# A change to a kernel

A Trainium2 kernel in Tile. Each change is traced through the code before it is run; then its result is given, and at the end why.

## The inputs

From the reference program:

~~~python
D_MODEL = 2048
BATCH = 1
SEQ = 256
DEPTH = 1
MIX_WIDTH = D_MODEL
HEAD_DIM = 128
DSWA_HEADS = (MIX_WIDTH // 2) // HEAD_DIM
DSWA_CONFIGS = ((128, 1), (512, 4), (2048, 16))
ROT_DIM = HEAD_DIM // 4
ROPE_THETA = 500000.0
MLA_HEADS = (MIX_WIDTH // 2) // HEAD_DIM
Q_LORA_RANK = 512
KV_LORA_RANK = 512
QK_NOPE_DIM = 128
QK_ROPE_DIM = 64
V_HEAD_DIM = 128
D_FF = 4 * D_MODEL
Q_BLOCK = 128
NORM_EPS = 1e-6
NEG_INF = -1e30
A_WIDTH = DSWA_HEADS * HEAD_DIM
IN_SPLITS = (A_WIDTH, 2 * A_WIDTH, 3 * A_WIDTH,
             3 * A_WIDTH + Q_LORA_RANK,
             3 * A_WIDTH + Q_LORA_RANK + KV_LORA_RANK)
IN_COLS = 3 * A_WIDTH + Q_LORA_RANK + KV_LORA_RANK + QK_ROPE_DIM
OUT_ROWS = DSWA_HEADS * HEAD_DIM + MLA_HEADS * V_HEAD_DIM
kernel_name = "hybrid_dilated_swa_mla_sandwich"
_drawn_inputs = setup_inputs
def setup_inputs(seed: int = 0) -> dict:
    key = jax.random.key(seed)
    ks = jax.random.split(key, 16)
    f32 = jnp.float32
    def w(k, shape, fan_in):
        return jax.random.normal(k, shape, f32) * (fan_in ** -0.5)
    def gain(k, n):
        return 1.0 + 0.05 * jax.random.normal(k, (DEPTH, n), f32)
    x = jax.random.normal(ks[0], (BATCH, SEQ, D_MODEL), f32)
    offset = jax.random.randint(ks[1], (BATCH, 1), 0, 2048, dtype=jnp.int32)
    positions = offset + jnp.arange(SEQ, dtype=jnp.int32)[None, :]
    return {
        "x": x,
        "positions": positions,
        "norm_attn_pre": gain(ks[2], D_MODEL),
        "norm_attn_post": gain(ks[3], D_MODEL),
        "w_in": w(ks[4], (DEPTH, D_MODEL, IN_COLS), D_MODEL),
        "q_latent_norm": gain(ks[5], Q_LORA_RANK),
        "kv_latent_norm": gain(ks[6], KV_LORA_RANK),
        "w_uq": w(ks[7], (DEPTH, Q_LORA_RANK, MLA_HEADS * (QK_NOPE_DIM + QK_ROPE_DIM)), Q_LORA_RANK),
        "w_ukv": w(ks[8], (DEPTH, KV_LORA_RANK, MLA_HEADS * (QK_NOPE_DIM + V_HEAD_DIM)), KV_LORA_RANK),
        "w_out": w(ks[9], (DEPTH, OUT_ROWS, D_MODEL), OUT_ROWS),
        "norm_mlp_pre": gain(ks[10], D_MODEL),
        "norm_mlp_post": gain(ks[11], D_MODEL),
        "w_up": w(ks[12], (DEPTH, D_MODEL, D_FF), D_MODEL),
        "w_down": w(ks[13], (DEPTH, D_FF, D_MODEL), D_FF),
    }
def setup_inputs(seed=0):
    import zlib
    import numpy as np
    out = dict(_drawn_inputs(seed))
    spreads = {}
    factors = {}
    for name, (base, spread) in spreads.items():
        noise = np.random.default_rng([zlib.crc32(name.encode()), seed]).standard_normal(out[name].shape)
        drawn = base * np.exp(spread * noise) if base else spread * noise
        out[name] = __import__('jax').numpy.asarray(drawn.astype(out[name].dtype))
    for name, factor in factors.items():
        out[name] = (out[name] * factor).astype(out[name].dtype)
    return out
~~~

## The kernel

This version passes the check below. Parts that the changes do not touch are left out, as marked.

~~~python
import numpy as np
import concourse.bass as bass
import concourse.tile as tile
from concourse import mybir
from concourse.masks import make_identity
F32 = mybir.dt.float32
F32R = mybir.dt.float32r
I32 = mybir.dt.int32
BF16 = mybir.dt.bfloat16
AF = mybir.ActivationFunctionType
OP = mybir.AluOpType
PSUM = bass.MemoryType.PSUM
P = 128
D = 2048
S = 256
NB = S // P
KD = D // P
HA = 8
HB = 8
NOPE = 128
RB = 64
RA = 32
QR = 512
KVR = 512
FF = 4 * D
EPS = 1e-6
THETA = 500000.0
CONFIGS = ((128, 1), (512, 4), (2048, 16))
NEG = -1e30
SCALE_A = 128.0 ** -0.5
SCALE_B = float((NOPE + RB)) ** -0.5
CW = 1024
MAGIC = 1.5 * 2.0 ** 23
PI_LO = 3.1415925
# ... lines 35 to 37 left out
def shape_constants(order):
    fa = (THETA ** (-np.arange(0, RA, 2, dtype=np.float64) / RA)).astype(np.float32)
    fb = (THETA ** (-np.arange(0, RB, 2, dtype=np.float64) / RB)).astype(np.float32)
    freq = np.concatenate([-fa, fa, -fb, fb, fa, fa, fb, fb])
    i = np.arange(P)[:, None] + P
    j = np.arange(2 * P)[None, :]
    dist = i - j
    count = np.zeros((P, 2 * P))
    for window, dil in CONFIGS:
        count += (dist >= 0) & (dist <= window) & (dist % dil == 0)
    bias_a = np.where(count > 0, np.log(np.maximum(count, 1)) / SCALE_A, NEG)
    bias_b = np.where(dist >= 0, 0.0, NEG)
    bias_a, bias_b = [m[order[:P]][:, order] for m in (bias_a, bias_b)]
    out = np.concatenate([np.broadcast_to(freq, (P, 192)), bias_a, bias_b], axis=1)
    return np.ascontiguousarray(out.astype(np.float32))
RAW_BUFS, W_BUFS, W_AHEAD, AHEAD_NORM = 5, 8, 6, 4
APART = (5, 7)
FINE = 6
X_PIECES = ((2, 1, 1), (3, 2, 2), (5, 4, 3), (8, 7, 3), (11, 10, 3), (14, 13, 3))
N_WARM = 8
B_ORDER = ("k0", "qr", "q0", "v0", "k1", "q1", "v1")
N_WORK = (4, 8)
D_TRIP, D_TURNS = (1.0, 6.0, 7.0), (3.5, 3.0)
OUT_PIECES = ((0, 0, 512), (1, 0, 512), (2, 0, 512), (3, 0, 256), (3, 256, 256))
DA = (3.0, 0.5, 3.0, 3.0, 4.0, 3.0, 0.5)
DB = (1.0, 0.5, 2.0, 3.0, 3.0, 2.0)
D_PAIR, D_KR = 3.5, 6.0
D_LOADED, D_LATENT = (13.0, 9.0), 3.0
D_X0, D_X, D_SS, D_TAB = 8.0, 3.0, 3.0, (14.0, 20.0)
D_NORM, D_HT, D_SECOND = 4.5, 1.5, 4.0
UP_STEP = 2.4
D_BACK, D_TURN, D_NEG, D_LO, D_ADD = 12.0, 8.0, 9.0, 2.0, 26.0
SUMS_AHEAD = 2
UP_PAIRS = [(), *[("ab", "ab2", "ab"), ("ab2", "ab", "ab2")] * 2, ("ab", "ab2", "ab"), ("ab2", "ab", "raw"),
            ("ab", "raw", "raw")]
def up_steps(first, *groups):
    steps = [("k", k) for k in first]
    for i, ks in enumerate(groups):
        steps += [("w", i)] + [("k", k) for k in ks]
    return steps
THREE = up_steps(range(6, 11), (11, 12), (13,), (14, 15))
UP_STEPS = [up_steps(range(16))] + [THREE] * 7
ST = 10 * 256
N_SEVEN = [sum(w == "w" for w, _ in steps) for steps in UP_STEPS]
DOWN_SEVEN = ((7, 9, 11, 13, 15, 19, 21, 23, 27, 29), range(3, 28, 2))
AWAY = range(3, 12, 2)
LATE = 10
SHARED = [k for k in DOWN_SEVEN[0] if k in DOWN_SEVEN[1]]
GT = FF // 512
DOWN_STEPS = [[s for kp in range(2 * GT)
               for s in ([("w", kp)] if kp in ws else [("k", 2 * kp), ("k", 2 * kp + 1)])] for ws in DOWN_SEVEN]
MM = 512 / 2400 + 0.0025
TR = 0.109
class Flow:
    def __init__(self):
        self.clock = 0.0
        self.chains = []
    def start(self, gen, delay=0.0):
        c = [self.clock + delay, gen]
        self.chains.append(c)
        return c
    def spend(self, us):
        self.clock += us
    def pump(self):
        while self.chains:
            c = min(self.chains, key=lambda c: c[0])
            if c[0] > self.clock:
                return
            self._step(c)
    def _step(self, c):
        try:
            c[0] = self.clock + next(c[1])
        except StopIteration:
            self.chains.remove(c)
    def until(self, reached):
        while not reached():
            c = min(self.chains, key=lambda c: c[0])
            self.clock = max(self.clock, c[0])
            self._step(c)
    def finish(self, *chains):
        self.until(lambda: not any(c in self.chains for c in chains))
class Weights:
    def __init__(self, nc, pool, split, bufs, ahead):
        self.nc, self.pool, self.split_fn = nc, pool, split
        self.bufs, self.limit, self.ahead = bufs, bufs, ahead
        self.specs, self.tiles, self.done = [], [], []
        self.first, self.after = {}, {}
    def plan(self, *spec):
        self.specs.append(spec)
        self.done.append(False)
        return len(self.specs) - 1
    def load(self, src, w, name):
        raw = self.pool.tile([P, CW], F32, tag="raw", bufs=RAW_BUFS, name=name)
        out = raw[:, :w]
        if len(src.shape) == 3:
            out = out.rearrange("p (k n) -> p k n", k=src.shape[1])
        self.nc.sync.dma_start(out=out, in_=src)
        return raw
    def emit(self, upto):
        upto = min(upto, self.done.index(False) + self.limit, len(self.specs))
        while len(self.tiles) < upto:
# ... lines 139 to 141 left out
            for f in self.first.pop(i, ()):
                f()
            if not make:
                src, nk, n, g = (*spec, None)[:4]
                w = nk * n
                raw = self.load(src if len(src.shape) == 3 else src.rearrange("(k p) n -> p k n", p=P), w, f"raw{i}")
                for f in self.after.pop(i, ()):
                    f()
            hi = self.pool.tile([P, CW], F32R, tag="hi", bufs=self.bufs, name=f"hi{i}")
            lo = self.pool.tile([P, CW], F32R, tag="lo", bufs=self.bufs, name=f"lo{i}")
# ... lines 152 to 155 left out
            def v(t):
                return t[:, :w].rearrange("p (k n) -> p k n", k=nk)
# ... lines 158 to 161 left out
    def get(self, i):
        self.emit(i + 1 + self.ahead)
        return self.tiles[i]
    def free(self, i):
        self.done[i] = True
class Chunk:
    def __init__(self, weights, src, c0, n, kpts, cuts=None, plan=True):
        self.n, self.cuts = n, cuts or [(0, n)]
        self.weights, self.src, self.c0, self.kpts = weights, src, c0, kpts
        self.tiles = []
        self.nk = sum(kpts)
        if plan:
            self.plan(len(kpts))
    def plan(self, n):
        for kp in self.kpts[len(self.tiles):len(self.tiles) + n]:
            k = sum(self.kpts[:len(self.tiles)])
            src = self.src[k * P:(k + kp) * P, self.c0:self.c0 + self.n]
            self.tiles.append((self.weights.plan(src, kp, self.n), k, kp))
class TwoChunk(Chunk):
    def __init__(self, weights, src, c0s):
        self.n, self.cuts, self.nk, self.tiles = 1024, [(0, 512), (512, 512)], KD, []
        two = src[:, c0s[0]:c0s[0] + 2048].rearrange("r (c n) -> r c n", c=2)[:, :, :512]
        for k in range(KD):
            rows = two[k * P:(k + 1) * P]
            if k == 0:
                self.split = [weights.plan(rows[:, c, :], 1, 512) for c in range(2)]
                self.tiles.append((self.split, k, 1))
            else:
                self.tiles.append((weights.plan(rows, 1, 1024), k, 1))
def layer(nc, tc, io):
    flow = Flow()
    def pool(name, side, **kw):
        return tc.alloc_tile_pool(name=name, bufs=1, side=side, **kw)
    con = pool("con", "left")
    spare_con = con.tile([P, 32], F32, name="spare_con")
    wp = pool("wp", "left")
    ps = tc.alloc_tile_pool(name="ps", bufs=1, space=PSUM)
    dram = tc.alloc_tile_pool(name="dram", bufs=1, space=bass.MemoryType.DRAM)
    turn = {}
    def bank(i, name):
        return ps.tile([P, 512], F32, tag=f"bank{i}", bufs=1, name=name)
    def next_bank(first, n, name):
        k = turn[first] = turn.get(first, -1) + 1
        return bank(first + k % n, name)
    def acc_bank(name):
        return next_bank(0, 4, name)
    def tp_bank(name):
        return next_bank(4, 2, name)
    def at_bank(name):
        return next_bank(6, 2, name)
    def mm(out, a, b, start, stop, cost=MM):
        nc.tensor.matmul(out, a, b, start=start, stop=stop)
        flow.spend(cost)
    def transpose(out, a):
        nc.tensor.transpose(out, a, ident)
        flow.spend(TR)
    def split(hi, lo, src, g=None):
        if g is not None:
            return split_gain(hi, lo, src, g)
        nc.scalar.activation(hi, src, AF.Copy)
        nc.vector.tensor_tensor(out=lo, in0=src, in1=hi.bitcast(F32), op=OP.subtract)
    def split_gain(hi, lo, src, g):
        nc.scalar.activation(hi, src, AF.Copy, scale=g)
        nc.vector.scalar_tensor_tensor(
            out=lo, in0=src, scalar=g, in1=hi.bitcast(F32), op0=OP.mult, op1=OP.subtract)
    def tok(t, k, b):
        return t[:, k, b * P:(b + 1) * P]
    weights = Weights(nc, wp, split, W_BUFS, W_AHEAD)
    gcol = con.tile([P, 8 + KD], F32, name="gcol")
    w_in, K2 = io["w_in"], [2] * (KD // 2)
    ch_a = {}
    for half in range(2):
        if not half:
            ch_a[0, "qk"] = TwoChunk(weights, w_in, (0, 1024))
        for i, nm in enumerate("qkv"):
            if half or nm == "v":
                ch_a[half, nm] = Chunk(weights, w_in, i * 1024 + half * 512, 512, K2)
    ch_ckv = Chunk(weights, w_in, 3 * 1024 + QR, KVR + RB, [1] * KD, [(0, 288), (288, 288)])
    ch_cq = Chunk(weights, w_in, 3 * 1024, QR, K2)
    ch_b = []
    for what in B_ORDER:
        first = {"q": 0, "k": 0, "v": HB * NOPE}[what[0]] + 512 * (2 if what == "qr" else int(what[1]))
        ch_b.append((what, Chunk(weights, io["w_uq" if what[0] == "q" else "w_ukv"], first, 512, [2, 2])))
    ch_o = [Chunk(weights, io["w_out"], n * 512, 512, K2, plan=False) for n in range(4)]
    for n, m in ((0, 4), (1, 4), (0, 2), (1, 2), (0, 2), (1, 2), (2, 8), (3, 8)):
        ch_o[n].plan(m)
    def up_weight(j, k):
        return io["w_up"][k * P:(k + 1) * P, j * CW:(j + 1) * CW]
    late = {}
    def seven(load, targets):
        st, tt, H = {}, nc.vector.tensor_tensor, 512
        def fetch():
            ab = st["ab"] = load()
            st["a"], st["b"] = [ab[:, :CW], ab[:, CW:]] if not isinstance(ab, list) else ab
        def sums():
            ab, a, b = st["ab"], st["a"], st["b"]
            t, u = st["t"], st["u"] = targets()
            if not isinstance(ab, list):
                two = [x.rearrange("p (k n) -> p k n", n=H) for x in (t, ab)]
                tt(out=two[0], in0=two[1][:, 0:2, :], in1=two[1][:, 1:4:2, :], op=OP.add)
            else:
                for x, o in ((a, 0), (b, H)):
                    tt(out=t[:, o:o + H], in0=a[:, o:o + H], in1=x[:, H:], op=OP.add)
            tt(out=u[:, :H], in0=t[:, :H], in1=b[:, H:], op=OP.add)
            tt(out=u[:, H:], in0=u[:, :H], in1=b[:, :H], op=OP.add)
        def b11(hi, lo):
            split(hi[:, :H], lo[:, :H], st["a"][:, :H])
        return (fetch, sums), [b11] + [lambda hi, lo, n=n: split(hi, lo, st[n]) for n in "but"]
    def load_two(raw, queue, src):
        queue.dma_start(out=raw.rearrange("p (k n) -> p k n", k=2), in_=src.rearrange("(k p) n -> p k n", p=P))
        return raw
    def seven_up(j, kp):
        def load():
            if UP_PAIRS[j][kp] == "raw":
                return [weights.load(up_weight(j, 2 * kp + i), CW, f"raw_w{j}_{kp}{i}") for i in range(2)]
            return load_two(late[UP_PAIRS[j][kp]], nc.gpsimd if (j, kp) > (1, 0) else nc.sync,
                            io["w_up"][2 * kp * P:(2 * kp + 2) * P, j * CW:(j + 1) * CW])
        return seven(load, lambda: [late["up"].tile([P, CW], F32, tag="T", bufs=2, name=f"{n}{j}_{kp}") for n in "tu"])
    def down_sums(c, kp):
        q = late["st"][:, 2 * CW:2 * CW + 512]
        k = 2 * (kp % 2)
        four_sums(q, uT[kp // 2][:, k:k + 2, :].rearrange("p k s -> p (k s)"))
        left[c, kp] = q
    def down_parts(c, kp):
        st = dpl["dp"].tile([P, CW], F32R, tag="s", bufs=2, name=f"s{c}_{kp}")
        return st, [[st[:, w * 512 + i * P:w * 512 + (i + 1) * P] for w in range(2)] for i in range(4)]
    def down_split(c, kp):
        q = left[c, kp]
        st, left[c, kp] = down_parts(c, kp)
        split(st[:, :512], st[:, 512:], q)
        skeep[kp] = st
    def down_back(c, kp):
        st, left[c, kp] = down_parts(c, kp)
        nc.gpsimd.dma_start(out=st.bitcast(F32), in_=skeep[kp])
    def plan_seven(fetch_sums, fs, after, more=(), late_sums=0, last=()):
        at = max(len(weights.specs) - SUMS_AHEAD, after)
        fetch, sums = fetch_sums
        for n, f in (*more, (0, fetch), (-late_sums, sums), *((0, f) for f in last)):
            weights.first.setdefault(at - n, []).append(f)
        return [weights.plan(f) for f in fs], len(weights.specs)
    wide_u, after = [], 0
# ... lines 303 to 310 left out
    def down_weight(c, k):
        return io["w_down"][k * P:(k + 1) * P, c * CW:(c + 1) * CW]
    def seven_down(c, kp):
        def load():
            n = DOWN_SEVEN[c].index(kp)
            raw = dpl["ab"]
            if n % 2:
                raw = late["u01" if c else "c"]
            return load_two(raw, nc.gpsimd if c or n > 1 else nc.sync, io["w_down"][2 * kp * P:(2 * kp + 2) * P, c * CW:(c + 1) * CW])
        return seven(load, lambda: [late["st"][:, i * CW:(i + 1) * CW] for i in range(2)])
# ... lines 321 to 331 left out
    def in_order(n, apart=(0, 0)):
        f, l = apart[0], n - apart[1]
        return ([(t, b) for b in range(NB) for t in range(f)] + [(t, b) for t in range(f, l) for b in range(NB)]
                + [(t, b) for b in range(NB) for t in range(l, n)])
    def proj(aT, chs, name, order=None, need=None, bank_of=None):
        accs = [[[(bank_of or acc_bank)(f"acc_{name}_{c}_{b}_{i}") for i in range(len(ch.cuts))] for b in range(NB)]
                for c, ch in enumerate(chs)]
        order = order or [(0, t, b) for t, b in in_order(len(chs[0].tiles))]
        left = {(c, b): len(ch.tiles) for c, ch in enumerate(chs) for b in range(NB)}
        uses = {}
        for c, t, b in order:
            ch = chs[c]
            i, k0, kp = ch.tiles[t]
            ws = [weights.get(x) for x in (i if isinstance(i, list) else [i])]
            i = i if isinstance(i, list) else [i]
            if need:
                need(k0 + kp - 1, b)
            if i[0] < FINE:
                hl = [(0, 0), (1, 0)], [(0, 1)]
            else:
                hl = [(0, 0), (0, 1), (1, 0)],
            for g, passes in enumerate(hl):
                for kk in range(kp):
                    k = k0 + kk
                    for j, (o, m) in enumerate(ch.cuts):
                        wt, o = (ws[j], 0) if len(ws) > 1 else (ws[0], o)
                        for p, (x, w) in enumerate(passes):
                            mm(accs[c][b][j][:, :m], tok(aT[x], k, b), wt[w][:, kk, o:o + m],
                               k == 0 and g == 0 and p == 0,
                               k == ch.nk - 1 and g == len(hl) - 1 and p == len(passes) - 1, MM * m / 512)
                    flow.pump()
            left[c, b] -= 1
            for x in i:
                uses[x] = uses.get(x, 0) + 1
                if uses[x] == NB:
                    weights.free(x)
            if not left[c, b]:
                yield c, b, accs[c][b]
    def rstd_of(ss, n, width, name, by=None):
        t = con.tile([P, n], F32, tag="rs_t", bufs=2, name=f"t_{name}")
        r = con.tile([P, n], F32, name=f"rstd_{name}")
        s, e = by or (1.0 / width, EPS)
        nc.vector.tensor_scalar(t, ss, s, e, op0=OP.mult, op1=OP.add)
        nc.gpsimd.tensor_tensor(out=r, in0=t, in1=neg_half.to_broadcast([P, n]), op=OP.pow)
        return r
# ... lines 377 to 379 left out
    mixT = [mix.tile([P, HA + HB, S], F32R, name=f"mixT_{w}") for w in ("hi", "lo")]
    mix.tile([P, 64], F32, name="mix_pad")
    xT = [pa.tile([P, KD, S], F32R, name=f"xT_{w}") for w in ("hi", "lo")]
    pa.tile([P, 96], F32, name="pa_pad")
    neg_half = con.tile([P, 1], F32, name="neg_half")
    nc.gpsimd.memset(neg_half, -0.5)
    ident = con.tile([P, P], F32, name="ident")
    make_identity(nc, ident)
    warm = con.tile([P, 1], F32, name="warm")
    if N_WARM:
        zero = mix.tile([P, 512], BF16, name="zero")
# ... lines 391 to 394 left out
    def x_load(k0, nk):
        raw = wp.tile([P, CW], F32, tag="raw", bufs=RAW_BUFS, name=f"xraw{k0}")
        v = raw[:, :nk * (S + 1)].rearrange("p (k s) -> p k s", k=nk)
        nc.sync.dma_start(out=v, in_=io["xt"][k0 * P:(k0 + nk) * P, :].rearrange("(k p) s -> p k s", p=P))
        return v
    def x_piece(k0, nk):
        v = x_load(k0, nk)
        for kk in range(nk):
            k = k0 + kk
            split_gain(xT[0][:, k, :], xT[1][:, k, :], v[:, kk, :S], v[:, kk, S:S + 1])
# ... lines 405 to 408 left out
    def x_first():
        nc.vector.tensor_scalar_mul(xT[0][:, 0, :], x0[:, :S], x0[:, S:])
        nc.vector.scalar_tensor_tensor(out=xT[1][:, 0, :], in0=x0[:, :S], scalar=x0[:, S:],
                                       in1=xT[0][:, 0, :].bitcast(F32), op0=OP.mult, op1=OP.subtract)
    weights.after[0] = [x_first]
    weights.emit(2)
    xs = []
    cst = mix.tile([P, 704], F32, name="cst")
    freq, bias_a, bias_b = cst[:, 0:192], cst[:, 192:448], cst[:, 448:704]
    pos_i = con.tile([P, NB], I32, name="pos_i")
    trig = mix.tile([P, 2, NB, 96], F32, name="trig")
    ss0 = con.tile([P, NB], F32, name="ss0")
    ss0h = con.tile([P, NB, 2], F32, name="ss0h")
    rstd0 = []
    def prelude():
        yield D_X0
        nc.scalar.dma_start(out=gcol, in_=io["gains"])
        xh = [[pa.tile([P, NB + 1, 512], F32, tag="qk"[b], name=f"xh{b}").rearrange("p b n -> p (b n)")[:, :CW],
               pa.tile([P, CW], F32, name=f"xh{b}b")] for b in range(NB)]
# ... lines 428 to 433 left out
        for b in range(NB):
            for pc in range(2):
                junk = pa.tile([P, 1024], BF16, tag="v", name=f"junk0_{b}{pc}")
# ... lines 437 to 440 left out
    def tables():
# ... lines 442 to 445 left out
        pos_f = con.tile([P, NB], F32, name="pos_f")
        nc.vector.tensor_copy(pos_f, pos_i)
        ang = pa.tile([P, 2, NB, 96], F32, tag="s", bufs=N_WORK[0], name="ang")
        kk_ = pa.tile([P, 2, NB, 96], F32, tag="s", bufs=N_WORK[0], name="kk_")
# ... lines 450 to 462 left out
    def rope(tmp_pool, dst, src, half, nh, first, name):
        w = 2 * half
        def table(i, lo, hi):
            return trig[:, i, :, first + lo:first + hi].unsqueeze(2).to_broadcast([P, NB, nh, hi - lo])
        t1 = tmp_pool.tile([P, NB, nh, w], F32, tag="rp1", bufs=1, name=f"rp1_{name}")
        t2 = tmp_pool.tile([P, NB, nh, w], F32, tag="rp2", bufs=1, name=f"rp2_{name}")
        nc.vector.tensor_tensor(out=t1, in0=src, in1=table(1, 0, w), op=OP.mult)
        nc.vector.tensor_tensor(out=t2[:, :, :, :half], in0=src[:, :, :, half:], in1=table(0, 0, half), op=OP.mult)
        nc.vector.tensor_tensor(out=t2[:, :, :, half:], in0=src[:, :, :, :half], in1=table(0, half, w), op=OP.mult)
        nc.vector.tensor_tensor(out=dst, in0=t1, in1=t2, op=OP.add)
    def softmax_pv(wk, dl, sc, bias, scale, v, head, name, need=lambda: True):
        n = N_WORK[wk is not pa]
        s = wk.tile([P, 384], F32, tag="s", bufs=n, name=f"s_{name}")
        pT = wk.tile([P, 384], F32, tag="pT", bufs=n, name=f"pT_{name}")
        st = wk.tile([P, 8], F32, tag="st", bufs=n, name=f"st_{name}")
        e = pT.rearrange("p (a k c) -> p k a c", a=4, k=3)
        spans = ((0, 1, bias[:, 128:256]), (1, 3, bias))
        for i, (f, l, m) in enumerate(spans):
            c = slice(f * P, l * P)
            nc.vector.tensor_tensor_reduce(
                out=s[:, c], in0=sc[:, c], in1=m, op0=OP.add, op1=OP.max, scale=1.0,
                scalar=-3e38, accum_out=st[:, i:i + 1])
        if isinstance(scale, float):
            scales = [scale] * 2
            nc.vector.tensor_scalar_mul(st[:, 2:4], st[:, 0:2], -scale)
        else:
            scales = [scale[:, 0, b:b + 1] for b in range(NB)]
            nc.vector.tensor_tensor(out=st[:, 2:4], in0=st[:, 0:2], in1=scale[:, 1, :], op=OP.mult)
        yield dl[2]
        for i, (f, l, m) in enumerate(spans):
            nc.scalar.activation(e[:, f:l], s[:, f * P:l * P].rearrange("p (k a c) -> p k a c", a=4, c=32),
                                 AF.Exp, bias=st[:, 2 + i:3 + i], scale=scales[i], accum_out=st[:, 4 + i:5 + i])
        yield dl[3]
        nc.vector.reciprocal(st[:, 6:8], st[:, 4:6])
        for i, (f, l, m) in enumerate(spans):
            nc.vector.tensor_scalar_mul(e[:, f:l], e[:, f:l], st[:, 6 + i:7 + i])
        yield D_TRIP[0]
        keep = dram.tile([P, 384], F32, name=f"keep_{name}")
        nc.gpsimd.dma_start(out=keep.rearrange("(a t) (q x) -> (t q) a x", a=4, q=4),
                            in_=pT.rearrange("m (a x) -> m a x", a=4))
        yield D_TRIP[1]
        nc.gpsimd.dma_start(out=s, in_=keep)
        yield D_TRIP[2]
        nc.vector.transpose(pT.rearrange("p (k q t) -> p k q t", k=3, q=4),
                            s.rearrange("p (q k c) -> p k q c", q=4, k=3))
        yield dl[5]
        while not need():
            yield 0.5
        o = at_bank(f"o_{name}")
        mm(o[:, :S], v[0], pT[:, :S], True, False, 2 * MM)
        mm(o[:, P:S], v[1], pT[:, S:384], False, True, MM)
        hi, lo = [t[:, head, :].rearrange("p (b t q) -> p b t q", b=NB, q=4) for t in mixT]
        split(hi, lo, o[:, :S].rearrange("p (b q t) -> p b t q", b=NB, q=4))
    def heads_a(qkv, half, hs, after, delay):
        while any(c in flow.chains for c in after):
            yield 0.5
# ... lines 519 to 529 left out
    def evac_a(t, accs, nm, half):
        while pre in flow.chains:
# ... lines 532 to 538 left out
        while tab in flow.chains:
# ... lines 540 to 544 left out
        keeps = [dram.tile([P, 512], F32, name=f"keep{nm}{half}{b}") for b in range(NB)]
        yield 2.0
        for b in range(NB):
            nc.gpsimd.dma_start(out=keeps[b].rearrange("(a t) (q c) -> (t q) a c", a=4, q=4),
                                in_=t[:, b + 1, :].rearrange("m (a c) -> m a c", a=4))
        yield 5.0
        for b in range(NB):
            nc.gpsimd.dma_start(out=t[:, b + 1, :], in_=keeps[b])
        yield D_LOADED[half]
        for b in range(NB):
# ... lines 555 to 560 left out
    for half in range(2):
        qkv = {}
        for nms in (("qk", "v") if not half else "qkv"):
            accs = [acc for _, _, acc in proj(xT, [ch_a[half, nms]], f"{nms}{half}",
                                              bank_of=at_bank if (half, nms) == (0, "v") else None)]
            for i, nm in enumerate(nms):
                if half and nm == "v":
                    flow.finish(*heads)
                if not half and nm != "v":
                    t = early.tile([P, NB + 1, 512], F32, name=f"{nm}_{half}")
                else:
                    t = pa.tile([P, NB + (nm != "v"), 512], F32, tag=nm, name=f"{nm}_{half}")
                qkv[nm] = t
                evacs.append(flow.start(evac_a(t, [[acc[i]] for acc in accs], nm, half)))
            flow.pump()
        flow.finish(*heads)
        heads = [flow.start(heads_a(qkv, half, (h,), evacs, 2.5 + h * D_TURNS[0]), 2.0) for h in range(4)]
    early.release()
    lat = pool("lat", "left")
    ckv = lat.tile([P, NB, KVR + RB], F32, name="ckv")
    cq = lat.tile([P, NB, QR], F32, tag="cq", name="cq")
    ss1 = con.tile([P, 2, NB], F32, name="ss1")
    latT = {"kv": [t[:, HA + 4:, :] for t in mixT]}
    def latent(c, i, n, pl):
        for b in range(NB):
            junk = pl.tile([P, 512], BF16, tag="junk", bufs=1, name=f"junk_{n}{b}")
            nc.scalar.activation(junk, c[:, b, :512], AF.Square, accum_out=ss1[:, i, b:b + 1])
        rstd = rstd_of(ss1[:, i, :], NB, 512, n)
        if n == "kv":
            yield 2.0
            for b in range(NB):
                nc.vector.tensor_scalar_mul(c[:, b, :512], c[:, b, :512], rstd[:, b:b + 1])
            yield 3.0
        else:
            for j, f in enumerate((SCALE_B, -SCALE_B)):
                nc.vector.tensor_scalar_mul(by_query[:, j], rstd, f)
        cT = latT[n]
        for k2 in range(2):
            t = tp_bank(f"c{n}t_{k2}")
            for kk in range(2):
                k = 2 * k2 + kk
                for b in range(NB):
                    transpose(t[:, kk * S + b * P:kk * S + (b + 1) * P], c[:, b, k * P:(k + 1) * P])
            for kk in range(2):
                k = 2 * k2 + kk
                g = (4 if n == "kv" else 0) + k
                split_gain(cT[0][:, k, :], cT[1][:, k, :], t[:, kk * S:(kk + 1) * S], gcol[:, g:g + 1])
            yield 1.0
# ... lines 609 to 611 left out
    kv_chain = flow.start(latent(ckv, 0, "kv", lat), D_LATENT)
    for _, b, acc in proj(xT, [ch_cq], "cq"):
        nc.scalar.activation(cq[:, b, :], acc[0], AF.Copy, scale=rstd0[0][:, b:b + 1])
    flow.finish(kv_chain, *heads)
    pa.release()
    pb = pool("pb", "right")
    krT = pb.tile([P, 2, S], F32, name="krT")
    by_query = pb.tile([P, 2, NB], F32, name="by_query")
    def shared_key():
        kr = pb.tile([P, NB, 2, RB], F32, name="kr")
        for j in range(2):
            rope(pb, kr[:, :, j:j + 1, :], ckv[:, :, 512:576].unsqueeze(2), RB // 2, 1, 32, f"kr{j}")
        nc.gpsimd.memset(krT, 0.0)
        yield 3.0
        t = tp_bank("krt")
        for b in range(NB):
            transpose(t[:, b * P:(b + 1) * P], kr[:, b].rearrange("p a d -> p (a d)"))
        for j in range(2):
            nc.vector.tensor_copy(krT[j * 64:(j + 1) * 64, j, :], t[j * 64:(j + 1) * 64, :S])
    latT["q"] = [pb.tile([P, 4, S], F32R, name=f"cqT_{w}") for w in ("hi", "lo")]
    pb.tile([P, 64], F32, name="pb_pad")
    q_chain = flow.start(latent(cq, 1, "q", lat), 2.0)
    kr_chain = flow.start(shared_key(), D_KR)
    kT = pb.tile([P, HB, S], F32, name="kT")
    qT = pb.tile([P, HB, S], F32, name="qT")
    qrT = pb.tile([P, HB // 2, S], F32, name="qrT")
    vB = pb.tile([P, NB, HB, 128], F32, name="vB")
    made = set()
    def columns(aT, ch, name):
        ws = [(weights.get(i), k0, kp) for i, k0, kp in ch.tiles]
        for h2 in range(2):
            acc = acc_bank(f"acc_{name}_{h2}")
            for h in range(2):
                c = (2 * h2 + h) * P
                for w, k0, kp in ws:
                    for kk in range(kp):
                        k = k0 + kk
                        for p, (x, y) in enumerate(((0, 0), (0, 1), (1, 0))):
                            mm(acc[:, h * S:(h + 1) * S], w[x][:, kk, c:c + P], aT[y][:, k, :],
                               k == 0 and p == 0, k == ch.nk - 1 and p == 2, MM * 288 / 544)
                    flow.pump()
            yield h2, acc
        for i, _, _ in ch.tiles:
            weights.free(i)
    def query_ropes(qr):
        for i in range(2):
            hs = slice(4 * i, 4 * i + 4)
            rope(pb, qr[:, :, hs, :], qr[:, :, hs, :], RB // 2, 4, 32, f"qr{i}")
            yield 4.0
        for i in range(2):
            t = tp_bank(f"qrt{i}")
            for j in range(2):
                for b in range(NB):
                    transpose(t[:, j * S + b * P:j * S + (b + 1) * P],
                              qr[:, b, 4 * i + 2 * j:4 * i + 2 * j + 2, :].rearrange("p h d -> p (h d)"))
            nc.vector.tensor_copy(qrT[:, 2 * i:2 * i + 2, :], t.rearrange("p (j s) -> p j s", j=2))
            yield 1.0
    turn_b = [0]
    def next_turn():
        turn_b[0] += 1
        yield 0
    def head_b(h):
        while not {f"k{h // 4}", f"q{h // 4}"} <= made or any(c in flow.chains for c in (qr_chain, kr_chain)):
            yield 0.5
        while turn_b[0] < h:
            yield 0.5
        sc = at_bank(f"sc_b{h}")
        for o, b in ((0, 0), (128, 1)):
            n = (b + 1) * P
            qs = slice(b * P, (b + 1) * P)
            mm(sc[:, o:o + n], qT[:, h, qs], kT[:, h, :n], True, False, (b + 1) * MM)
            mm(sc[:, o:o + n], qrT[:, h // 2, qs], krT[:, h % 2, :n], False, True, (b + 1) * MM)
        flow.start(next_turn(), D_TURNS[1])
        yield DB[1]
        yield from softmax_pv(pb, DB, sc, bias_b, by_query, [vB[:, b, h, :] for b in range(NB)], HA + h, f"b{h}",
                              lambda: f"v{h // 4}" in made)
        made.add(h)
    workers = []
    for what, ch in ch_b:
        if what == "qr":
            flow.finish(q_chain)
        if what in ("qr", "v0", "v1"):
            if what == "qr":
                qr = lat.tile([P, NB, HB, RB], F32, tag="cq", name="qr")
            for _, b, acc in proj(latT["q" if what == "qr" else "kv"], [ch], what):
                if what == "qr":
                    out = qr[:, b].rearrange("p h d -> p (h d)")
                else:
                    i = 4 * int(what[1])
                    out = vB[:, b, i:i + 4, :].rearrange("p h d -> p (h d)")
                nc.scalar.activation(out, acc[0], AF.Copy)
            if what == "qr":
                qr_chain = flow.start(query_ropes(qr), 1.0)
        else:
            t, i = qT if what[0] == "q" else kT, 4 * int(what[1])
            for h2, acc in columns(latT["q" if what[0] == "q" else "kv"], ch, what):
                h = i + 2 * h2
                nc.scalar.activation(t[:, h:h + 2, :].rearrange("p h s -> p (h s)"), acc, AF.Copy)
        made.add(what)
        if what == "q0":
            workers = [flow.start(head_b(h), DB[0]) for h in range(HB)]
    ssy = [con.tile([P, 4], F32, name=f"ssy{b}") for b in range(NB)]
    ssx = [con.tile([P, 4], F32, name=f"ssx{b}") for b in range(NB)]
    gg4, gg = con.tile([P, 4], F32, name="gg4"), con.tile([P, 1], F32, name="gg")
    ssr = [con.tile([P, 2], F32, name=f"ssr{b}") for b in range(NB)]
    rstd2 = [None] * NB
    parts = [0] * NB
    def out_evac(n, b, a):
        po, yg, g_post = late["po"], late["yg"], late["g_post"]
        c = slice(n * 512, (n + 1) * 512)
        junk = po.tile([P, 512], BF16, tag="junk", bufs=1, name=f"junko{n}{b}")
        nc.scalar.activation(junk, a, AF.Square, accum_out=ssy[b][:, n:n + 1])
        nc.vector.tensor_tensor(out=yg[b][:, c], in0=a, in1=g_post[:, c], op=OP.mult)
    pw, pwi = [con.tile([P, NB], F32, name=n) for n in ("pw", "pwi")]
    pws = con.tile([P, 4, NB], F32, name="pws")
    pwk, pwn = dram.tile([P, NB], F32, name="pwk"), spare_con[:, :NB]
    xkeep = [dram.tile([P, D], F32, name=f"xkeep{b}") for b in range(NB)]
    def by_quarter(rows):
        return rows.rearrange("(t q) d -> q t d", q=4)
    def powers():
        po, g_post = late["po"], late["g_post"]
        yield 8.0
        for n in range(4):
            junk = po.tile([P, 512], BF16, tag="junk", bufs=1, name=f"junkg{n}")
# ... lines 736 to 743 left out
        nc.vector.tensor_scalar_mul(pwi, pwi, 0.5)
        nc.gpsimd.dma_start(out=pwk, in_=pwi)
        for i, (v, c) in enumerate(((pwi, 1.0 / D), (pwi, EPS), (pw, EPS))):
            nc.vector.scalar_tensor_tensor(out=pws[:, i, :], in0=v, scalar=c, in1=v, op0=OP.mult, op1=OP.mult)
        for q in range(4):
            nc.gpsimd.dma_start(out=pwn[32 * q:32 * q + 32], in_=by_quarter(pwk)[q])
        for b in range(NB):
            for c in (slice(0, CW), slice(CW, D)):
                nc.vector.tensor_scalar_mul(xs[b][:, c], xs[b][:, c], pw[:, b:b + 1])
                yield 1.5
    def residual(b):
        po, yg, hT = late["po"], late["yg"], late["hT"]
        nc.vector.reduce_sum(ssr[b][:, 0:1], ssy[b], axis=mybir.AxisListType.X)
        r = rstd_of(ssr[b][:, 0:1], 1, D, f"post{b}", (pws[:, 0, b:b + 1], pws[:, 1, b:b + 1]))
        def update(ns):
            cs = [slice(n * 512, (n + 1) * 512) for n in ns]
            for c in cs:
                nc.vector.scalar_tensor_tensor(out=xs[b][:, c], in0=yg[b][:, c], scalar=r, in1=xs[b][:, c],
                                               op0=OP.mult, op1=OP.add)
        update((0, 1))
        yield D_NORM
        for n in range(4):
# ... lines 766 to 769 left out
            if n in (0, 1):
                update((n + 2,))
            split(hT[0][:, 4 * n:4 * n + 4, b * P:(b + 1) * P], hT[1][:, 4 * n:4 * n + 4, b * P:(b + 1) * P], tv)
            parts[b] += 1
            yield D_HT
        nc.sync.dma_start(out=xkeep[b], in_=xs[b])
        for n in range(4):
            c = slice(n * 512, (n + 1) * 512)
            junk = po.tile([P, 512], BF16, tag="junk", bufs=1, name=f"junkx{n}{b}")
            nc.scalar.activation(junk, xs[b][:, c], AF.Square, accum_out=ssx[b][:, n:n + 1])
# ... lines 780 to 784 left out
    def heads_done(k, b):
        if k >= HA:
            flow.until(lambda: k - HA in made)
    def h_done(k, b):
        flow.until(lambda: 4 * parts[b] > k)
    res = [None] * NB
    for ns in ((0, 1), (2,), (3,)):
        if len(ns) == 2:
            order = [(c, t, b) for ts in (range(4), range(4, 6), range(6, 8)) for c in range(2) for t in ts for b in range(NB)]
        else:
            order = [(0, t, b) for t, b in in_order(8, (0, APART[0] if ns == (3,) else 0))]
        for c, b, acc in proj(mixT, [ch_o[n] for n in ns], f"o{ns[0]}", order, heads_done):
            n = ns[c]
            if not late:
                flow.finish(*workers)
                pb.release()
                lat.release()
                hp = pool("hp", "left")
                late["hT"] = [hp.tile([P, KD, S], F32R, name=f"hT_{w}") for w in ("hi", "lo")]
                po = late["po"] = pool("po", "right")
                late["g_post"] = po.tile([P, D], F32, name="g_post")
                nc.sync.dma_start(out=late["g_post"],
                                  in_=io["norm_attn_post"].partition_broadcast(P).rearrange("p o d -> p (o d)"))
                late["yg"] = [po.tile([P, D], F32, name=f"yg{b}") for b in range(NB)]
                for b_ in range(NB):
                    xs.append(po.tile([P, D], F32, name=f"x{b_}"))
# ... lines 811 to 813 left out
            if n == 3:
                flow.finish(pw_chain)
                weights.ahead = AHEAD_NORM
                res[b] = flow.start(residual(b), b * D_SECOND)
# ... lines 818 to 820 left out
    def u_tile(j):
        if j not in uT:
            if j in (0, 1, 10, 11, 12, 13):
                t2 = late["u01" if j < 2 else "ab2" if j < 12 else "ab"][:, j % 2 * CW:(j % 2 + 1) * CW]
            else:
                tag = {"tag": "T", "bufs": 2} if j > 13 else {"tag": f"uT{j}", "bufs": 1}
                t2 = late["up"].tile([P, CW], F32, name=f"uT{j}", **tag)
            uT[j] = t2.rearrange("p (k s) -> p k s", k=4)
        return uT[j]
    def up_evac(j, b, acc, order):
        yield UP_STEP * order
        if j < GT - 2:
            r = late["up"].tile([P, 512], F32, tag="r", bufs=3, name=f"r{j}_{b}")
        else:
            r = u_tile(j)[:, 2 * b:2 * b + 2, :].rearrange("p k s -> p (k s)")
        nc.scalar.activation(r, acc, AF.Relu, scale=rstd2[b])
        nc.scalar.activation(r, r, AF.Square)
        keep = dram.tile([P, 512], F32, name=f"rkeep{j}_{b}")
        nc.scalar.dma_start(out=keep.rearrange("(a t) (q c) -> (t q) a c", a=4, q=4),
                            in_=r.rearrange("m (a c) -> m a c", a=4))
        flow.start(turn_u(j, b, keep), D_BACK + (8.0 if (j, b) == (GT - 1, NB - 1) else 0.0))
    turned = set()
    def turn_u(j, b, keep):
        o = 2 * b + j % 2
        if j < GT - 2:
            x = closing()[o]
        else:
            x = late["up"].tile([P, 512], F32, tag="r", bufs=3, name=f"x{j}_{b}")
# ... lines 849 to 856 left out
    def lo_away(g):
        ukeep[g] = dram.tile([P, CW], F32, name=f"ukeep{g}")
        u = uT[g].rearrange("p k s -> p (k s)")
        for h in range(2):
            c = slice(h * 512, (h + 1) * 512)
            t = late["up"].tile([P, 512], F32, tag="r", bufs=3, name=f"neg{g}_{h}")
            nc.scalar.activation(t.bitcast(F32R), u[:, c], AF.Copy, scale=-1.0)
# ... lines 864 to 876 left out
    def split_u(c, g):
        flow.until(lambda: g in turned)
        if (c, g) == (0, 0):
            uh, ul = [wp.tile([P, CW], F32R, tag=w, bufs=W_BUFS, name=f"u{w}0").rearrange("p (k s) -> p k s", k=4)
                      for w in ("hi", "lo")]
        else:
            uh = dpl["dp"].tile([P, 4, S], F32R, tag="uhi", bufs=2, name=f"uhi{c}_{g}")
# ... lines 884 to 893 left out
    def lo_tile(c, g):
        if c and g > 3 and g % 4 in (0, 3):
            return late["up"].tile([P, 4, S], F32R, tag="uT4" if g % 4 else "uT2", bufs=1, name=f"ulo{c}_{g}")
        return dpl["dp"].tile([P, 4, S], F32R, tag="ulo", bufs=2, name=f"ulo{c}_{g}")
    def load_lo(c, g, ul=None):
        if ul is None:
            ul = u_lo[c, g] = lo_tile(c, g)
        nc.gpsimd.dma_start(out=ul.rearrange("p k s -> p (k s)").bitcast(F32), in_=ukeep[g])
    def keep_u(g):
        ukeep[g] = dram.tile([P, CW], F32, name=f"ukeep{g}")
        nc.sync.dma_start(out=ukeep[g], in_=us[0, g][1].rearrange("p k s -> p (k s)").bitcast(F32))
    def keep_s(kp):
        st, skeep[kp] = skeep[kp], dram.tile([P, CW], F32, name=f"skeep{kp}")
        nc.sync.dma_start(out=skeep[kp], in_=st.bitcast(F32))
    def four_sums(q, f):
        tt = nc.vector.tensor_tensor
        fs, qs = [x.rearrange("p (k s) -> p k s", s=P) for x in (f, q)]
        tt(out=qs[:, 0:2], in0=fs[:, 0:2], in1=fs[:, 1:4:2], op=OP.subtract)
        tt(out=qs[:, 2], in0=qs[:, 0], in1=fs[:, 3], op=OP.add)
        tt(out=qs[:, 3], in0=fs[:, 2], in1=qs[:, 2], op=OP.subtract)
# ... lines 914 to 917 left out
        hs = [t[:, k:k + 2, :].rearrange("p k s -> p (k s)") for t in hT]
# ... lines 919 to 921 left out
        fs, qs = [x.rearrange("p (k s) -> p k s", s=P) for x in (f, q)]
# ... lines 923 to 938 left out
    def all_sums():
        for kp in range(2):
            yield from left_sums(kp)
        yield 8.0
        yield from left_sums(2)
    def three(out, a, w, first, last):
        for i, (x, y) in enumerate(((0, 0), (0, 1), (1, 0))):
            mm(out, a[x], w[y], first and i == 0, last and i == 2)
    def seven_products(ts, left, accs, m, first, last, m_first=False):
        (a11, a12, a22), (s3, s1, s2, s4) = left
        prods = ((a11, 0, 0, 1), (a12, 1, 0, (0, 0)), (s4, 1, 1, (0, 1)), (s2, 2, 0, 6), (a22, 2, 1, (1, 0)),
# ... lines 950 to 960 left out
    def close(c, m):
        tt = nc.vector.tensor_tensor
        nc.scalar.activation(c[0], m[1], AF.Copy)
        for out, x, y, op in ((1, m[6], c[0], OP.subtract), (2, m[7], c[1], OP.subtract),
                              (3, m[5], c[2], OP.subtract), (1, m[5], c[1], OP.add)):
            tt(out=c[out], in0=x, in1=y, op=op)
        return dict(zip(PARTS, c))
    def closing():
        return [late["c"][:, i * 512:(i + 1) * 512] for i in range(4)]
    PARTS = ((0, 0), (0, 1), (1, 0), (1, 1))
    evac = []
    for j in range(FF // CW):
        at = {bn: 4 * (j % 2) + i for i, bn in enumerate(PARTS)}
# ... lines 974 to 981 left out
        for t, b in order:
            what, k, tiles = steps[t]
            if (j, t, b) == (0, 8, 0):
# ... lines 985 to 988 left out
                late["st"] = late["up"].tile([P, ST], F32R, tag="st", bufs=1, name="st")
                for n in ("ab", "ab2", "c", "u01"):
                    late[n] = late["up"].tile([P, 2 * CW], F32, name=n)
# ... lines 992 to 1031 left out
    ssd = [con.tile([P, 4], F32, name=f"ssd{b}") for b in range(NB)]
    def down_mm(c, u, k, b, n, w, first, last):
        three(y[b][2 * c + n], [tok(u[x], k % 4, b) for x in range(2)], [t[:, 0, n * 512:n * 512 + 512] for t in w],
              first, last)
    def spare(i, n):
        return uT[i + n // 2].rearrange("p k s -> p (k s)")[:, (n % 2) * 512:(n % 2) * 512 + 512]
    def square(n, b, of=None):
        junk = dpl["dp"].tile([P, 512], BF16, tag="junk", bufs=1, name=f"junkd{n}{b}")
        nc.scalar.activation(junk, y[b][n] if of is None else of, AF.Square, accum_out=ssd[b][:, n:n + 1])
    def gain(n, b):
        yg[n, b] = spare(2 * b, n)
        nc.vector.tensor_tensor(out=yg[n, b], in0=y[b][n], in1=spare(4, n), op=OP.mult)
    def final(b):
        part = con.tile([P, 2], F32, name=f"part{b}")
# ... lines 1046 to 1048 left out
        t = con.tile([P, 1], F32, tag="rs_f", bufs=2, name=f"t_fin{b}")
        r = con.tile([P, 1], F32, name=f"rstd_fin{b}")
# ... lines 1051 to 1074 left out
    def load_gain(n, out):
        nc.sync.dma_start(out=out, in_=io["norm_mlp_post"][:, n * 512:(n + 1) * 512]
                          .partition_broadcast(P).rearrange("p o d -> p (o d)"))
    def half_evac(more, g_half):
        order = [(b, n) for n in range(2) for b in range(NB)]
        for b, n in order:
            yg[n, b] = more[b, n]
            nc.vector.tensor_tensor(out=yg[n, b], in0=y[b][n], in1=yg[n, b], op=OP.add)
        added[0] = True
        yield 20.0
        for b, n in order:
            square(n, b, yg[n, b])
            yield 4.0
            nc.vector.tensor_tensor(out=yg[n, b], in0=yg[n, b], in1=g_half[n], op=OP.mult)
            yield 1.0
    added = [False]
    def three_more(out, a, w):
        for x, z in ((0, 0), (0, 1), (1, 0)):
            nc.tensor.matmul(out, a[x], w[z], start=False, stop=(x, z) == (1, 0), skip_group_check=True)
            flow.spend(MM)
    hp.release()
    dp = dpl["dp"] = pool("dp", "left")
    late["st"] = up.tile([P, ST], F32, tag="st", bufs=1, name="st_down")
    dpl["ab"] = dp.tile([P, 2 * CW], F32, name="ab_down")
    us, loaded = {(0, 0): u_next}, [0]
    for c in range(2):
# ... lines 1101 to 1104 left out
        for t, (what, k, tiles) in enumerate(wide_d[c]):
# ... lines 1106 to 1138 left out
            if (c, what, k) == (0, "k", 36):
                g_half = [late["up"].tile([P, 512], F32, tag="r", bufs=3, name=f"g_half{n}") for n in range(2)]
# ... lines 1141 to 1197 left out
def build(nc, arrays):
    io = {n: nc.dram_tensor(f"in_{n}", a.shape, mybir.dt.from_np(a.dtype), kind="ExternalInput").ap()
          for n, a in arrays.items()}
    io["out"] = nc.dram_tensor("out_0", (S, D), F32, kind="ExternalOutput").ap()
    with tile.TileContext(nc) as tc, tc.manual_schedule():
        layer(nc, tc, io)
def kernel(**inputs):
    import concourse.bacc as bacc
    from concourse.bass_utils import run_bass_kernel_spmd
    nc = bacc.Bacc("TRN2", target_bir_lowering=False, num_devices=1)
    arrays = arrays_of({n: np.asarray(v) for n, v in inputs.items()})
    build(nc, arrays)
    r = run_bass_kernel_spmd(nc, [{f"in_{n}": a for n, a in arrays.items()}], core_ids=[0])
    return r.results[0]["out_0"].reshape(1, S, D)
~~~

## The check

Each version is built for the chip and then run in the instruction-level simulator with its race detector on. The run must end, and the outputs must be finite and agree with the reference within bounds. A version can fail by a data race, a semaphore race, a deadlock, NaN or inf, wrong values, a read of memory that it has not written, or a refusal by the build. The simulator fills memory that was never written with NaN and refuses most reads of bytes that still belong to an earlier tile. Tile gives a tile its slot at its first write; tiles of one tag take their slots in the order in which the code first writes them, while other ready work may be reordered; a deadlock over slots is found when the kernel is built.

## Change 1, to the kernel above

~~~diff
--- before.py
+++ after.py
@@ -61,7 +61,7 @@
 OUT_PIECES = ((0, 0, 512), (1, 0, 512), (2, 0, 512), (3, 0, 256), (3, 256, 256))
 DA = (3.0, 0.5, 3.0, 3.0, 4.0, 3.0, 0.5)
 DB = (1.0, 0.5, 2.0, 3.0, 3.0, 2.0)
-D_PAIR, D_KR = 3.5, 6.0
+D_PAIR, D_KR, D_PAIR_B = 3.5, 6.0, 1.5
 D_LOADED, D_LATENT = (13.0, 9.0), 3.0
 D_X0, D_X, D_SS, D_TAB = 8.0, 3.0, 3.0, (14.0, 20.0)
 D_NORM, D_HT, D_SECOND = 4.5, 1.5, 4.0
@@ -209,8 +209,8 @@
         return next_bank(4, 2, name)
     def at_bank(name):
         return next_bank(6, 2, name)
-    def mm(out, a, b, start, stop, cost=MM):
-        nc.tensor.matmul(out, a, b, start=start, stop=stop)
+    def mm(out, a, b, start, stop, cost=MM, at=None):
+        nc.tensor.matmul(out, a, b, start=start, stop=stop, tile_position=at)
         flow.spend(cost)
     def transpose(out, a):
         nc.tensor.transpose(out, a, ident)
@@ -615,19 +615,18 @@
     flow.finish(kv_chain, *heads)
     pa.release()
     pb = pool("pb", "right")
-    krT = pb.tile([P, 2, S], F32, name="krT")
+    krT = pb.tile([P, S], F32, name="krT")
+    pb.tile([P, S], F32, name="krT_pad")
     by_query = pb.tile([P, 2, NB], F32, name="by_query")
     def shared_key():
         kr = pb.tile([P, NB, 2, RB], F32, name="kr")
         for j in range(2):
             rope(pb, kr[:, :, j:j + 1, :], ckv[:, :, 512:576].unsqueeze(2), RB // 2, 1, 32, f"kr{j}")
-        nc.gpsimd.memset(krT, 0.0)
         yield 3.0
         t = tp_bank("krt")
         for b in range(NB):
             transpose(t[:, b * P:(b + 1) * P], kr[:, b].rearrange("p a d -> p (a d)"))
-        for j in range(2):
-            nc.vector.tensor_copy(krT[j * 64:(j + 1) * 64, j, :], t[j * 64:(j + 1) * 64, :S])
+        nc.vector.tensor_copy(krT, t[:, :S])
     latT["q"] = [pb.tile([P, 4, S], F32R, name=f"cqT_{w}") for w in ("hi", "lo")]
     pb.tile([P, 64], F32, name="pb_pad")
     q_chain = flow.start(latent(cq, 1, "q", lat), 2.0)
@@ -670,23 +669,28 @@
     def next_turn():
         turn_b[0] += 1
         yield 0
-    def head_b(h):
-        while not {f"k{h // 4}", f"q{h // 4}"} <= made or any(c in flow.chains for c in (qr_chain, kr_chain)):
+    def pair_b(i):
+        hs = 2 * i, 2 * i + 1
+        while not {f"k{i // 2}", f"q{i // 2}"} <= made or any(c in flow.chains for c in (qr_chain, kr_chain)):
             yield 0.5
-        while turn_b[0] < h:
+        while turn_b[0] < i:
             yield 0.5
-        sc = at_bank(f"sc_b{h}")
-        for o, b in ((0, 0), (128, 1)):
-            n = (b + 1) * P
-            qs = slice(b * P, (b + 1) * P)
-            mm(sc[:, o:o + n], qT[:, h, qs], kT[:, h, :n], True, False, (b + 1) * MM)
-            mm(sc[:, o:o + n], qrT[:, h // 2, qs], krT[:, h % 2, :n], False, True, (b + 1) * MM)
-        flow.start(next_turn(), D_TURNS[1])
-        yield DB[1]
+        scs = [at_bank(f"sc_b{h}") for h in hs]
+        blocks = [(slice(128 * b, 128 * b + (b + 1) * P), slice(b * P, (b + 1) * P), (b + 1) * P) for b in range(NB)]
+        for sc, h in zip(scs, hs):
+            for o, qs, n in blocks:
+                mm(sc[:, o], qT[:, h, qs], kT[:, h, :n], True, False, n / P * MM)
+        for o, qs, n in blocks:
+            for j, sc in enumerate(scs):
+                r = slice(64 * j, 64 * j + 64)
+                mm(sc[:, o], qrT[r, i, qs], krT[r, :n], False, True, n / P * MM / 2, (64 * j, 0))
+        flow.start(next_turn(), 2 * D_TURNS[1])
+        for j, (sc, h) in enumerate(zip(scs, hs)):
+            flow.start(rest_b(h, sc), DB[1] + j * D_PAIR_B)
+    def rest_b(h, sc):
         yield from softmax_pv(pb, DB, sc, bias_b, by_query, [vB[:, b, h, :] for b in range(NB)], HA + h, f"b{h}",
                               lambda: f"v{h // 4}" in made)
         made.add(h)
-    workers = []
     for what, ch in ch_b:
         if what == "qr":
             flow.finish(q_chain)
@@ -709,7 +713,8 @@
                 nc.scalar.activation(t[:, h:h + 2, :].rearrange("p h s -> p (h s)"), acc, AF.Copy)
         made.add(what)
         if what == "q0":
-            workers = [flow.start(head_b(h), DB[0]) for h in range(HB)]
+            for i in range(HB // 2):
+                flow.start(pair_b(i), DB[0])
     ssy = [con.tile([P, 4], F32, name=f"ssy{b}") for b in range(NB)]
     ssx = [con.tile([P, 4], F32, name=f"ssx{b}") for b in range(NB)]
     gg4, gg = con.tile([P, 4], F32, name="gg4"), con.tile([P, 1], F32, name="gg")
@@ -796,7 +801,7 @@
         for c, b, acc in proj(mixT, [ch_o[n] for n in ns], f"o{ns[0]}", order, heads_done):
             n = ns[c]
             if not late:
-                flow.finish(*workers)
+                flow.until(lambda: made.issuperset(range(HB)))
                 pb.release()
                 lat.release()
                 hp = pool("hp", "left")
~~~

### Trace

1. The hunks in order.
 - The constants gain `D_PAIR_B = 1.5`.
 - `mm` gains `at=None`, passed on as `tile_position`.
 - `krT` shrinks from `[P, 2, S]` to `[P, S]`, with a pad tile `krT_pad` of `[P, S]`. The zero memset and the two half copies become one `tensor_copy(krT, t[:, :S])`.
 - `head_b` becomes `pair_b(i)` plus `rest_b(h, sc)`. It touches `qT`, `kT`, `qrT`, `krT`, PSUM banks 6 and 7 (through `at_bank`), and `turn_b`.
 - `workers` goes away and four `pair_b` chains start after "q0".
 - Before `pb.release()`, the wait becomes `flow.until(lambda: made.issuperset(range(HB)))`.

2. The `mm` default. Every other caller passes no `at`, so `tile_position=None` goes to `nc.tensor.matmul`. The transposes and `three_more` bypass `mm`. Only the rope matmuls carry a position, `(0, 0)` or `(64, 0)`.

3. The size of `krT`. Before: 2*256*4 = 2048 bytes per partition. After: 1024 for `krT` plus 1024 for the pad. The later tiles of `pb` see the same total, so no space question arises.

4. The contents of `krT`. `kr` is `[P, NB, 2, RB]`, and both j are filled by `rope` from the same `ckv[:, :, 512:576]`. The transpose of `kr[:, b]` viewed as "p (a d)" gives rows 0..63 = key for a=0 and rows 64..127 = key for a=1, the same values. Columns 0..127 come from b=0 and 128..255 from b=1. One copy of `t[:, :S]` therefore writes all 128 rows and 256 columns. Does the lost memset leave unwritten bytes? The new readers are `krT[r, :n]` with n = 128 or 256, all covered. The zeros were needed only to mask the other head in a K=128 contraction; K=64 needs none. VectorE may read PSUM and write SBUF. Closed by `nc.vector.tensor_copy(krT, t[:, :S])`.

5. The head selection. `qrT` slot 2i'+j' holds heads 4i'+2j' and the next one, as rows (h d). For pair i, `qrT[r, i, qs]` with r = 0:64 gives head 2i, and r = 64:128 gives head 2i+1. Pair 0: heads 0, 1; pair 2: heads 4, 5 in slot 2; pair 3: heads 6, 7 in slot 3. The indices agree with the old `h // 2` and `h % 2`.

6. Legality of the row tiles. The operands start at partition 0 or 64 and the output at partition 0. The positions are (0, 0) and (64, 0), which match the start partitions as the Trainium skill's TensorE page demands. K=64, M=128, N=128 or 256, within one bank.

7. Do two row tiles write one bank at once? `scs` takes two successive turns of `at_bank`, so the two heads always lie in different banks of 6 and 7. j=0 always writes the first, j=1 always the second. The rope matmuls alternate between them and each bank sees only one 64-row tile. The preceding K=128 matmul into a bank uses all rows, including those of the tile. The PSUM page's collision concerns different row tiles of one mode; this closes on `for j, sc in enumerate(scs)`.

8. Accumulation groups in one bank. `blocks` evaluates to:
 - b=0: columns 0:128, qs 0:128, n=128.
 - b=1: columns 128:384, qs 128:256, n=256.
 The old order for a head was: start on 0:128, accumulate on 0:128 with stop, start on 128:384, accumulate on 128:384 with stop. One group was open at a time.
 The new order for head 0 in its bank is:
 - nope, 0:128, `True, False`: bits cleared, then set on columns 0..127; data = nope part.
 - nope, 128:384, `True, False`: what happens to the bits of columns 0..127?
 - rope, 0:128, `False, True`.
 - rope, 128:384, `False, True`.
 The Trainium skill's PSUM page says that a matmul that starts a group clears the bits, not the data, over the whole 2 KiB bank on the quadrants it writes. Both outputs cover all 128 partitions, hence all four quadrants. The second start thus clears the bits of columns 0..127.

9. The consequence. The rope matmul of block 0 has `start` False and finds clear bits on 0:128, so it overwrites. `sc[:, 0:128]` then holds only the rope product; the nope product q·k over 128 dims is gone. The rope matmul for 128:384 finds its bits set (by the second start) and adds correctly. In the second bank the order is the same for head 1. TensorE completes matmuls in program order and they share the banks, so no schedule restores the sum. Pairs 1, 2 and 3 repeat it: all 8 MLA heads, queries of block 0.

10. Is the loss visible? `softmax_pv` reads `sc[:, 0:128]` with `bias[:, 128:256]` as span 0. The scores stay finite, and the exponent subtracts the row maximum, so no NaN or inf arises. Every query of the first 128 tokens gets weights from 64 of 192 dims. `mixT` heads 8..15 for those tokens are wrong, which is half the rows contracted with `w_out`. With drawn unit-scale projections this is a large error, not rounding.

11. Would a check refuse the two open groups? `three_more` passes `skip_group_check=True`, so some group check exists, but its rule is not printed. What the code and bits show is finite wrong data.

12. Slots of banks 6 and 7. A pair now takes both banks at once; its reads come at `DB[1]` = 0.5 and 0.5 + 1.5 = 2.0 after the pair. The next turn comes after 2 * 3.0 = 6.0, so `sc` of pair i is read before pair i+1 writes. Could an `o` of an earlier head fall between? If one did, its PE matmul would need a bank whose `sc` reduce is traced later on VectorE, behind the `split` subtract that reads `o`. That is a cycle.
 The `o` of head 0 comes about 0.5+2+3+1+6+7+2-0.5+0.5 = 21.5 after its pair, head 1 about 23.0. Pairs are about 1.9 + 6 plus polling apart, roughly 8.4, so pair 3 starts near 23 to 25 after pair 0 ended. That is close to the `o` of head 1. The exact clock depends on pump slips, and `columns` has parts left out of what can be resolved here, so the collision is possible, not established.

13. Chains and waits. `pair_b` starts `rest_b` and ends; `made.add(h)` comes at the end of `rest_b`. The new `until` needs integers 0..7 in `made`, so all `mixT` writes and last reads of `pb` are traced before `pb.release()`. `heads_done` still uses `k - HA in made`. `s`, `pT` and `st` have `N_WORK[1]` = 8 buffers for 8 heads. These close.

14. Weighing. The fault of steps 8 and 9 is met on every schedule: the second start in the bank erases the written-bits under the still open block-0 group. The bank-slot cycle of step 12 would be met earlier, at the build, but it hangs on timings that cannot be fixed exactly. The forecast is a run that ends with finite outputs that differ from the reference.

Verdict before the run: it gives wrong values (chance of passing: 4 in 100).

### Result

The version deadlocked.

~~~text
DeadlockException: Deadlock detected!
Tile raw100_2645 (needed by I-2646, InstDMACopy from kernel.py::134) is waiting for a slot of tag 'raw' of pool 'wp' (bufs=5); all of that tag's slots are held by raw95_2511, raw96_2544, raw97_2568, raw98_2599, raw99_2624.
Tile o_b0_2494 (needed by I-2495, InstMatmult from kernel.py::213) is waiting for a slot of tag 'bank6' of pool 'ps' (bufs=1); all of that tag's slots are held by sc_b6_2483.
If the tiles on a line above must be live at the same time, raise bufs= for their tag or give some of them another tag.
  line 1214, in kernel: build(nc, arrays)
  line 1207, in build: with tile.TileContext(nc) as tc, tc.manual_schedule():
~~~

## Trying a fix

Step 12's cycle is met: `o_b0_2494` (I-2495) wants `bank6` while `sc_b6_2483` awaits its reduce; the `raw` line likely follows from it. A repair can hold `o` back while any `sc` is unread, and order each block's groups so that steps 8 and 9 no longer hold.

~~~diff
--- before.py
+++ after.py
@@ -670,4 +670,5 @@
         turn_b[0] += 1
         yield 0
+    unread = set()
     def pair_b(i):
         hs = 2 * i, 2 * i + 1
@@ -678,8 +679,8 @@
         scs = [at_bank(f"sc_b{h}") for h in hs]
         blocks = [(slice(128 * b, 128 * b + (b + 1) * P), slice(b * P, (b + 1) * P), (b + 1) * P) for b in range(NB)]
-        for sc, h in zip(scs, hs):
-            for o, qs, n in blocks:
+        unread.update(hs)
+        for o, qs, n in blocks:
+            for sc, h in zip(scs, hs):
                 mm(sc[:, o], qT[:, h, qs], kT[:, h, :n], True, False, n / P * MM)
-        for o, qs, n in blocks:
             for j, sc in enumerate(scs):
                 r = slice(64 * j, 64 * j + 64)
@@ -689,6 +690,7 @@
             flow.start(rest_b(h, sc), DB[1] + j * D_PAIR_B)
     def rest_b(h, sc):
+        unread.discard(h)
         yield from softmax_pv(pb, DB, sc, bias_b, by_query, [vB[:, b, h, :] for b in range(NB)], HA + h, f"b{h}",
-                              lambda: f"v{h // 4}" in made)
+                              lambda: f"v{h // 4}" in made and not unread)
         made.add(h)
     for what, ch in ch_b:
~~~

`unread.discard(h)` and the reduces of `sc` run in one step, so no `o` is traced between a pair's scores and their reads. Each block's group closes before the next start in its bank, and the two rope matmuls stay adjacent. The polls cannot stall, since the first step of `rest_b`, which discards `h`, waits for nothing. What remains is a shifted clock that could expose another order of slots, and row tiles that no run has yet checked for values. Chance of passing: 82 in 100.

The patched version passed the check.

The run confirms that the patched version builds and gives right values in the simulator; it was not run on a chip. The patch cures the fault: no `o` takes a bank while a pair's scores are unread. Holding `o` back is one way, not the only one: tracing a pair's reads in the step that writes its scores would also keep an `o` from coming between. It gives up the order with all four nope matmuls first, and an `o` may wait a little longer. The hunk that closes each block's group was not tested alone, so its need is not proven by a run. That the `raw` line follows from the same stall is also untested.

## Why change 1 failed

The rule that decides the case is the check's own: a tile gets its slot at its first write, and tiles of one tag are first written in the order of the code. So an `o` first written after the scores, whose reader on VectorE is traced ahead of the scores' reads, cannot share their bank. That VectorE keeps the traced order under `tc.manual_schedule()` is inferred; the message names only the slots. In the first kernel `head_b` took one bank, so the next `o` got the other.

The value fault of steps 8 and 9 rests on the PSUM page of the Trainium skill: a start clears the written-bits of its whole bank on the quadrants it writes. The first kernel closed each block's group before the next start.

On a chip. The build stops while the instructions are being ordered, so no program exists and nothing reaches a chip.

The trace in hindsight. Step 12 found this cycle but left it as "possible, not established", and step 14 ranked it below a value fault that needs a finished build. Nothing in the failing version holds an `o` back: `need` tests only `f"v{h // 4}" in made`.

The step's numbers were also loose. Pair 3 can start about 21.9 after pair 0 ends (three turns of 6.0 and two pairs of 9 * `MM`, about 1.94 each), plus polling, which can be before the step's "23 to 25". The step also says that `columns` has parts left out, but `columns` is printed whole. The window from the pair's first matmul to its first read is about 1.94 + 0.5 wide. `o_b0`, due at 21.5 plus any slip, lies beside it; the step looked at head 1. Its claim that `sc` of a pair is read before the next pair writes said nothing about an `o`.

Steps 8 and 9 hold by the rule on written-bits above, but no run showed wrong values from them.

To carry over. When a change makes one step take every bank of a rotation and defers the reads to later chains, check that no other chain can take one of those banks and have its own reader traced ahead of those reads on the same engine. Rank a slot cycle at the build ahead of any value fault.
